# A change to a kernel

A Trainium2 kernel in raw Bass. Each change is traced through the code before it is run; then its result is given, and at the end why.

## The inputs

From the reference program:

~~~python
D_MODEL = 1024
BATCH = 1
SEQ = 1024
DEPTH = 2
N_META = 16
N_MIXERS = 2
N_CONV_LAYERS = (DEPTH + 1) // 2
N_GLA_LAYERS = DEPTH // 2
DN_ALPHA = (2 * DEPTH) ** 0.25
DN_BETA = (8 * DEPTH) ** -0.25
LN_EPS = 1e-5
RMS_EPS = 1e-6
CONV_CH = D_MODEL
CONV_TAPS = 31
CONV_IN = 3 * CONV_CH
GLA_HEADS = 4
GLA_DK = D_MODEL // 2
GLA_DV = D_MODEL
GLA_HK = GLA_DK // GLA_HEADS
GLA_HV = GLA_DV // GLA_HEADS
GLA_GATE_RANK = 16
GLA_TAU = 16.0
GLA_CHUNK = 64
GLA_IN = 2 * GLA_DK + 2 * GLA_DV + GLA_GATE_RANK
DEPTH_2 = 1
D_PLE = 256
D_MIX = D_MODEL
ATTN_HEADS = 8
HEAD_DIM = 64
D_ATTN = ATTN_HEADS * HEAD_DIM
POOL_WINDOWS = (2, 4, 8, 16)
POOL_GROUPS = len(POOL_WINDOWS)
D_POOL = D_MIX - D_ATTN
POOL_CH = D_POOL // POOL_GROUPS
D_IN = 3 * D_ATTN + ATTN_HEADS + D_POOL
D_FF = int(math.ceil(8 * D_MODEL / 3 / 256) * 256)
Q_BLOCK = 128
_drawn_inputs = setup_inputs
def setup_inputs(seed=0):
    out = dict(first_inputs(seed))
    for name, value in second_inputs(seed + 1).items():
        if name != "x":
            out[name + "_2"] = value
    return out
def setup_inputs(seed=0):
    import zlib
    import numpy as np
    out = dict(_drawn_inputs(seed))
    spreads = {}
    factors = {'conv_b_in': 8.0,
     'conv_b_dw': 8.0,
     'conv_norm_g': 8.0,
     'conv_norm_b': 8.0,
     'gla_b_a': 8.0,
     'gla_norm_g': 25.161,
     'g_ple_2': 3.591,
     'conv_b_out': 2.79}
    for name, (base, spread) in spreads.items():
        noise = np.random.default_rng([zlib.crc32(name.encode()), seed]).standard_normal(out[name].shape)
        drawn = base * np.exp(spread * noise) if base else spread * noise
        out[name] = __import__('jax').numpy.asarray(drawn.astype(out[name].dtype))
    for name, factor in factors.items():
        out[name] = (out[name] * factor).astype(out[name].dtype)
    return out
~~~

## The kernel

This version passes the check below. Parts that the changes do not touch are left out, as marked.

~~~python
from contextlib import ExitStack
import concourse.bass as bass
from concourse import mybir
ALU = mybir.AluOpType
ACT = mybir.ActivationFunctionType
F32 = mybir.dt.float32
F32R = mybir.dt.float32r
I32 = mybir.dt.int32
P = 128
D = 1024
SEQ = 1024
META = 16
T = META + SEQ
KT = D // P
NX = SEQ // P
HALF = 512
TAPS = 31
# ... lines 18 to 21 left out
RMS_EPS = 1e-6
UNIT = 256
GH, GK, GV = 4, 128, 256
TAU = 16.0
# ... lines 26 to 50 left out
def after(eng, sem, value, base=0):
    if value > 0:
        eng.wait_ge(sem, base + value)
def hybrid_block(nc, I, out):
    ctx = ExitStack()
    with ctx:
# ... lines 57 to 131 left out
        v6 = at("v6", [P, NX, HALF], W0)
# ... lines 133 to 139 left out
        mix_ss = at("mix_ss", [P, NX, 2], C0 + 1600)
        sums_bc = at("sums_bc", [P, HALF], Z0 + 32768)
        sums_rep = at("sums_rep", [P, HALF], Z0 + 32768 + 2048)
# ... lines 143 to 175 left out
        PS = ctx.enter_context(nc.psum_tensor("PS", [P, 8, 512], F32))
# ... lines 177 to 218 left out
        def load_unit(sp, u):
# ... lines 220 to 239 left out
            elif u < U_AV:
                src = unit_src(I["w_in_2"][0], 3 * HALF + AH + (u - U_AU) * UNIT)
            elif u < U_FFN:
                src = unit_src(I["w_in_2"][0], 2 * HALF + (u - U_AV) * UNIT)
# ... lines 244 to 255 left out
        def unit_high(act, u, slot):
            buf, ready, _ = raw_of(u)
            act.wait_ge(ready, raw_count(u))
            nc.scalar.copy(wh[slot][:], buf[:]).then_inc(unit_hi, 1)
# ... lines 260 to 280 left out
        def channel_part(h, l, t, chunks, c, bank, x=(xh, xl)):
# ... lines 282 to 285 left out
        def channel_tile(h, l, t, chunks, bank, x=(xh, xl)):
# ... lines 287 to 291 left out
        def dense_split(act_of, w_of, bank):
            return products([act_of(k) + w_of(k) for k in range(KT)], [(0, HALF), (HALF, HALF)], lambda c, cn: PS[:, bank + c, :])
        def dense_stage(act_of, w_of, bank, first=False, last=False):
            for k in range(KT):
                for half in range(2):
                    ins = nc.tensor.matmul(PS[:, bank + half, :], act_of(k), w_of(k)[:, half * HALF:(half + 1) * HALF],
                                           start=first and k == 0, stop=last and k == KT - 1)
# ... lines 299 to 337 left out
        def inputs_scalar(act):
            for t, (c0, n) in enumerate(TILES):
                act.wait_ge(turned, t + 1)
                nc.scalar.copy(xh[:, :, c0:c0 + n], blocks(4 + 2 * (t % 2))[:, :, 0:n]).then_inc(part_hi, 1)
# ... lines 342 to 370 left out
        def out_of_banks(eng_op, dst, bank, width=352, cols=T):
# ... lines 372 to 377 left out
        def conv_chunk_left(act, tile, c):
# ... lines 379 to 381 left out
            bias = lambda r, k: conv_vec[:, k, TAPS + 3 + r:TAPS + 4 + r]
            act.wait_ge(conv_tile, 3 * tile + c + 1)
            if u >= 8:
# ... lines 385 to 387 left out
                ins = nc.scalar.activation(silu_z[:, k, c0:c0 + cn], src, ACT.Silu, bias=bias(2, k))
            elif t == 0:
                ins = nc.scalar.activation(glu[:, u, PAD + c0:PAD + c0 + cn], src, ACT.Identity, bias=bias(0, u))
            else:
                after(act, glu_ready, u - 1)
                ins = nc.scalar.activation(gate_part[u % 2][:, c0:c0 + cn], src, ACT.Sigmoid, bias=bias(1, u))
            ins.then_inc(conv_left, 1)
        def conv_in_scalar(act):
            def scale_tap(n):
# ... lines 397 to 400 left out
                nc.scalar.activation(tap_part[n % 3][:], glu[:, k, VEC_TAPS + j:VEC_TAPS + j + T], ACT.Copy, scale=w).then_inc(tap_scaled, 1)
# ... lines 402 to 441 left out
        def conv_vector(dve):
            dve.wait_ge(pads_ready, 1)
            half = VEC_TAPS // 2
            acc = [PS[:].rearrange("p b n -> p (b n)")[:, 3 * HALF + e * T:3 * HALF + (e + 1) * T] for e in range(2)]
# ... lines 446 to 493 left out
        def conv_norm_vector(dve):
# ... lines 495 to 498 left out
            def normalise(c):
# ... lines 500 to 502 left out
                dve_own.step(dve, nc.vector.reciprocal(rstd, rstd))
# ... lines 504 to 534 left out
        def conv_norm_scalar(act):
# ... lines 536 to 539 left out
            def deviation(c):
                c0, cn = CHUNKS3[c]
                act.wait_ge(var_ready, c + 1)
                nc.scalar.activation(conv_std[:, c0:c0 + cn], PS[:, 3 + c, 0:cn], ACT.Sqrt, bias=LN_EPS).then_inc(std_ready, 1)
            def silu(c):
                act.wait_ge(conv_normed, c + 1)
                for k in range(KT):
                    x = fine(c)[:, k, :]
                    nc.scalar.activation(x, x, ACT.Silu, bias=conv_vec[:, k, TAPS + 2:TAPS + 3],
                                         scale=conv_vec[:, k, TAPS + 1:TAPS + 2]).then_inc(conv_silu, 1)
            def high(c):
                c0, cn = CHUNKS4[c]
                act.wait_ge(conv_gated, c + 1)
                nc.scalar.copy(xh[:, :, c0:c0 + cn], fine(c)).then_inc(gated_hi, 1)
# ... lines 554 to 599 left out
        def conv_out_tensor(pe):
# ... lines 601 to 607 left out
            dense_stage(lambda k: xh[:, k, 0:P], lambda k: of_slots(CO_SLOTS, k)[0], 0, first=True)
# ... lines 609 to 638 left out
        def layer_norm_rows(dve, x, n, count, gain, shift):
            for h in range(2):
                last = nc.vector.bn_stats(STATS[0:n, h * 6:(h + 1) * 6], x[0:n, h * HALF:(h + 1) * HALF])
# ... lines 642 to 647 left out
            dve_own.step(dve, nc.vector.reciprocal(RSTD[0:n, :], STD[0:n, :]))
# ... lines 649 to 672 left out
        def conv_out_scalar(act):
            def high(t):
                c0, n = TILES[t]
                act.wait_ge(turned, H1 + t + 1)
                nc.scalar.copy(xh[:, :, c0:c0 + n], blocks(6)[:, :, 0:n]).then_inc(part_hi, 1)
            for t, (c0, n) in enumerate(TILES):
                act.wait_ge(row_var, t + 1)
                nc.scalar.activation(STD[0:n, :], VAR[0:n, :], ACT.Sqrt, bias=LN_EPS).then_inc(row_std, 1)
# ... lines 681 to 764 left out
        def gla_in_scalar(act):
            act.wait_ge(conv_gated, len(CHUNKS4))
            act.wait_ge(dense_done, 9)
            for i in range(8):
                act.wait_ge(gqk_tile, i + 1)
                scale = GK ** -0.5 if i < GH else 1.0
                out_of_banks(lambda o, x: nc.scalar.activation(o, x, ACT.Copy, scale=scale), qk[:, i, :], 3 * (i % 2))\
                    .then_inc(gqk_left, 1)
            act.wait_ge(gqk_tile, 9)
            out_of_banks(lambda o, x: nc.scalar.copy(o, x[0:32]), a1[0:32, :], 0).then_inc(gqk_left, 1)
            soft_parts(act, 0)
            decays(act, 0)
            for h in range(GH):
                for t, (c0, n) in enumerate(TILES):
# ... lines 779 to 781 left out
                    nc.scalar.copy(dst, PS[0:n, 3 + q % 3, 0:GV]).then_inc(gv_left, 1)
# ... lines 783 to 836 left out
        def r_products(pe, c, first, end):
            cols = slice(TILES[c][0], TILES[c][0] + P)
            for n in range(first, end):
# ... lines 840 to 895 left out
        def copy_keys(act, c):
# ... lines 897 to 899 left out
            nc.scalar.copy(k_rows[0:n].rearrange("p h t -> p (h t)"), PS[0:n, 0, :]).then_inc(k_rows_done, 1)
        def soft_parts(act, c):
# ... lines 902 to 907 left out
            act_own.step(act, nc.scalar.activation(x, x, ACT.Exp, scale=-1.0))
            nc.scalar.activation(x, x, ACT.Ln, bias=1.0).then_inc(soft_ready, 1)
        def decays(act, c):
# ... lines 911 to 913 left out
            for h in range(GH):
                last = nc.scalar.activation(k_decayed[:, h, 0:n], decay[:, h, 0:n], ACT.Exp,
                                            bias=chunk_sum(c)[:, h:h + 1], scale=-1 / TAU)
# ... lines 917 to 919 left out
        def factors(act, c, g):
            act.wait_ge(arg_ready, 2 * (c - 1) + g + 1)
            nc.scalar.activation(ARGS[g][:], ARGS[g][:], ACT.Exp, scale=1 / TAU).then_inc(arg_exp, 1)
        def gla_scalar(act):
            for c, (c0, n) in enumerate(TILES):
                if 0 < c < NX:
                    copy_keys(act, c)
                if c > 0:
                    nc.scalar.activation(q_decayed[:], decay[:], ACT.Exp, scale=1 / TAU).then_inc(qdec_exp, 1)
# ... lines 929 to 940 left out
                if c > 0:
# ... lines 942 to 947 left out
                    nc.scalar.copy(v_rows[:, c - 1, :], banks(1, 2)).then_inc(o_kept, 1)
# ... lines 949 to 1065 left out
        def gla_gate_scalar(act):
            act.wait_ge(o_kept, NX)
            nc.scalar.activation(SS_O, SS_O, ACT.Sqrt, scale=1 / GV, bias=RMS_EPS).then_inc(rstd_own, 1)
# ... lines 1069 to 1080 left out
        def gla_gate_vector(dve):
# ... lines 1082 to 1085 left out
            dve_own.step(dve, nc.vector.reciprocal(SS_O, SS_O))
# ... lines 1087 to 1139 left out
        def gla_out_tensor(pe):
# ... lines 1141 to 1153 left out
            dense_stage(lambda k: xh[:, k, 0:P], lambda k: of_slots(GO_SLOTS, k)[0], 0, first=True)
# ... lines 1155 to 1179 left out
        def gla_out_scalar(act):
            def high(j):
                act.wait_ge(turned, N5 + j + 1)
                nc.scalar.copy(xh[:, :, j * P:(j + 1) * P], blocks(6)).then_inc(part_hi, 1)
            def gla_high(j):
                act.wait_ge(gla_turned, j + 1)
                nc.scalar.copy(xh[:, :, j * P:(j + 1) * P], blocks(4)).then_inc(gla_hi, 1)
            gla_high(0)
            for j in range(NX):
# ... lines 1189 to 1191 left out
                nc.scalar.activation(STD, VAR, ACT.Sqrt, bias=LN_EPS).then_inc(row_std, 1)
# ... lines 1193 to 1196 left out
                nc.scalar.activation(stat[:, 17:18], stat[:, 16:17], ACT.Sqrt, scale=1 / D, bias=RMS_EPS).then_inc(h2_std, 1)
# ... lines 1198 to 1201 left out
        def gla_out_vector(dve):
# ... lines 1203 to 1212 left out
            for j in range(NX):
# ... lines 1214 to 1225 left out
                dve_own.step(dve, nc.vector.reciprocal(stat[:, 18:19], stat[:, 17:18]))
# ... lines 1227 to 1242 left out
        def attn_in_sync(sp):
            sp.dma_start(f_raw[:], I["w_in_2"][0][:, 3 * HALF:3 * HALF + AH].rearrange("(k p) n -> p k n", p=P)).then_inc(f_in, 16)
# ... lines 1245 to 1260 left out
            own.step(pool, nc.gpsimd.tensor_copy(fh[:], f_pad[:]))
            own.step(pool, nc.gpsimd.tensor_tensor(fl[:], f_pad[:], fh[:].bitcast(F32), ALU.subtract))
            own.step(pool, nc.gpsimd.memset(causal[:], 0.0))
            own.step(pool, nc.gpsimd.affine_select(out=causal[:], in_=causal[:], compare_op=ALU.is_ge, fill=MASKED, base=0,
                                             pattern=[[-1, P]], channel_multiplier=1))
            for u in range(U_AQK + 2, U_FFN):
                before = u - 2
                pool.wait_ge(in6_tile, 2 * (before - U_AQK + 1) + (before >= U_AU))
                split_unit(pool, u, (u + 1) % 2)
        def attn_in_tensor(pe):
            for n in range(1, 4):
                pe.wait_ge(unit_ready, U_AQK + n + 1)
                for t in range(2):
                    pe.wait_ge(in6_left, 2 * n + t + 1)
                    slot = (n + 1) % 2
                    channel_tile(wh[slot], wl[slot], t, CHUNKS2, 2 * t).then_inc(in6_tile, 1)
            pe.wait_ge(f_split, 4)
            pe.wait_ge(in6_left, N_QK + 1)
            channel_tile(fh, fl, 0, CHUNKS2, 0).then_inc(in6_tile, 1)
            for slot in range(2):
                pe.wait_ge(unit_ready, U_AU + slot + 1)
                for t in range(2):
                    q = N_QK + 1 + 2 * slot + t
                    pe.wait_ge(in6_left, q + 1)
                    channel_tile(wh[1 - slot], wl[1 - slot], t, CHUNKS2, 2 * (q % 2)).then_inc(in6_tile, 1)
            for slot in range(2):
                pe.wait_ge(unit_ready, U_AV + slot + 1)
                for j in range(NX):
                    q = slot * NX + j
                    pe.wait_ge(v6_left, q + 1)
                    token_tile(1 - slot, j * P, 4 + j % 4).then_inc(v6_tile, 1)
        def attn_in_scalar(act):
            act.wait_ge(dense_done, Y5 + NX)
            for i in range(N_QK):
                act.wait_ge(in6_tile, i + 1)
                nc.scalar.activation(aqk[:, i, :], banks(2 * (i % 2), 2), ACT.Copy, scale=-AD ** -0.5 if i < 4 else 1.0)\
                    .then_inc(in6_left, 1)
            act.wait_ge(f_in, 32)
            act.wait_ge(in6_tile, N_QK + 1)
            nc.scalar.activation(f_soft[:], banks(0, 2)[0:AH, :], ACT.Abs, bias=B_F).then_inc(f_abs, 1)
            act.wait_ge(f_abs, 1)
            act_own.step(act, nc.scalar.activation(f_soft[:], f_soft[:], ACT.Exp, scale=-1.0))
            nc.scalar.activation(f_soft[:], f_soft[:], ACT.Ln, bias=1.0).then_inc(f_soft_ready, 1)
            act.wait_ge(in6_left, 2 + N_QK + 1)
            for g in range(4):
                q = N_QK + 1 + g
                act.wait_ge(in6_tile, q + 1)
                nc.scalar.copy(pool_u[:, g, :], banks(2 * (q % 2), 2)).then_inc(in6_left, 1)
            act.wait_ge(unit_ready, U_FFN)
            for q in range(2 * NX):
                half, j = divmod(q, NX)
                act.wait_ge(v6_tile, q + 1)
                nc.scalar.copy(v6[:, j, half * UNIT:(half + 1) * UNIT], PS[:, 4 + j % 4, 0:UNIT]).then_inc(v6_left, 1)
        def attn_in_vector(dve):
            nc.vector.memset(stat[:, 90:91], 0.0).then_inc(in6_left, 2)
            nc.vector.memset(stat[:, 91:92], 0.0).then_inc(v6_left, 4)
            for t in range(16):
                nc.vector.memset(inv_count[:, t:t + 1], 1.0 / (t + 1)).then_inc(count_ready, 1)
            dve.wait_ge(f_abs, 1)
            dve_own.step(dve, nc.vector.tensor_scalar(f_logit[:], banks(0, 2)[0:AH, :], B_F, 0.0, ALU.add, ALU.min))
            nc.vector.memset(stat[:, 89:90], 0.0).then_inc(in6_left, 1)
            dve.wait_ge(f_soft_ready, 1)
            nc.vector.tensor_tensor_scan(f_cum[:], f_logit[:], f_soft[:], 0.0, ALU.add, ALU.subtract).then_inc(f_cum_ready, 1)
        pool_ready = sem("pool_ready")
        (score_done, score_ready, prob_ready, prob_turned, prob_left, prob_kept, pv_done) = (
            sem(s) for s in ("score_done", "score_ready", "prob_ready", "prob_turned", "prob_left", "prob_kept", "pv_done"))
        mask_done, sq_added = sem("mask_done"), sem("sq_added")
        tail_pe, tail_act, tail_dve = sem("tail_pe"), sem("tail_act"), sem("tail_dve")
        SPREAD, POOLED, SUMMED = 1, 2, 3
        SPREAD_LEFT, SQUARED, SS_LEFT = 1, 2, 3
        SUMS, ATTN_LEFT, POOL_LEFT = 1, 2, 3
        def of_turn(turn, part):
            return 3 * turn + part
        LAST_SUM = of_turn(NX, 1)
        def summed_at(turn):
# ... lines 1336 to 1344 stand in the diff
        PAIRS = STEPS // 2
        SPLIT = STEPS - AH
        PER = AH // 2
        def step(s):
            turn, h = divmod(s, AH)
            return NX - 1 - turn, turn, h
        def row_of(turn):
            return NX - 1 - turn
        def first_blocks(i):
            return (i + 2) // 2
        def low_score(s):
            return stat[:, 56 + s % 4:57 + s % 4]
        def row_sums(turn):
            return stat[:, 60 + 8 * (turn % 2):68 + 8 * (turn % 2)]
        def block_cols(i):
            return slice(i * P, (i + 1) * P)
        def quarter(bank):
            return PS[:, bank, :].rearrange("p (k q) -> p k q", k=4)
        def turn_at(p, k):
            turn = p // PER - 1
            return turn if p % PER == k and 0 <= turn < NX else None
        def square_sums(pe, turn):
            pe.wait_ge(sq_added, turn + 1)
            pe.wait_ge(tail_dve, of_turn(min(turn + 1, NX - 1), POOL_LEFT))
            for e in range(2):
                c0 = 4 * (turn % 2) + 2 * e
                last = nc.tensor.matmul(PS[:, 7, c0:c0 + 2], sq_sum[:, e, :], ones_mean[:, 0:2], start=True, stop=True)
            last.then_inc(tail_pe, 1)
        ROW_TERMS = [(e, k, m) for e in range(2) for k in range(4 * e, 4 * e + 4) for m in range(3)]
        def half_bank(q, e):
            return 2 * ((2 * q + e) % 3)
        def mix_product(q, e, k, m, half):
            x = (xl7 if m == 2 else xh7)[:, k, block_cols(row_of(q))]
            cols = slice(half * HALF, (half + 1) * HALF)
            out = PS[:, half_bank(q, e) + half, :]
            begin, end = k == 4 * e and m == 0, k == 4 * e + 3 and m == 2
            if m == 1 and k >= 4:
                return nc.tensor.matmul(out.rearrange("p (c n) -> p c n", c=4), x, mo_l_v6[:, 4 * half:4 * half + 4, k - 4, :], start=begin, stop=end)
            w = mo_l_pool if m == 1 else mo_h
            return nc.tensor.matmul(out, x, w[:, k, cols], start=begin, stop=end)
        def attn_tensor(pe):
            pe.wait_ge(f_split, 4 + 2)
            pe.wait_ge(in6_left, N_QK + 7)
            pe.wait_ge(v6_left, 4 + 2 * NX)
            def scores(p):
                i, _, h0 = step(2 * p)
                after(pe, score_ready, 2 * p)
                n, k = (i + 1) * P, h0 // 2
                for c0 in range(0, n, 512):
                    cn = min(512, n - c0)
                    for e in range(2):
                        rows = slice(e * AD, (e + 1) * AD)
                        ins = nc.tensor.matmul(PS[:, 2 * e + c0 // 512, 0:cn], aqk[rows, k, i * P:(i + 1) * P],
                                               aqk[rows, 4 + k, c0:c0 + cn], start=True, stop=True)
                        if c0 + cn == n:
                            ins.then_inc(score_done, 1)
            def turn_probs(s):
                i, _, _ = step(s)
                a = first_blocks(i)
                pe.wait_ge(prob_ready, s + 1)
                after(pe, prob_left, s)
                after(pe, prob_kept, min(s, SPLIT))
                for kb in range(i + 1):
                    b = kb if kb < a else 4 + kb - a
                    last = nc.tensor.transpose(blocks(4)[:, b, :], score[s % 4][:, block_cols(kb)], ident[:])
                last.then_inc(prob_turned, 1)
            def values(p):
                i, turn, h0 = step(2 * p)
                pe.wait_ge(prob_left, 2 * p + 2)
                pe.wait_ge(prob_kept, min(2 * p + 2, SPLIT))
                if h0 == 0 and turn > 0:
                    pe.wait_ge(tail_dve, of_turn(turn - 1, ATTN_LEFT))
                for kb in range(i + 1):
                    for e in range(2):
                        h = h0 + e
                        ins = nc.tensor.matmul(PS[e * AD:(e + 1) * AD, 6, block_cols(h0 // 2)], v6[:, kb, h * AD:(h + 1) * AD],
                                               prob_t[(2 * p + e) % 4][:, block_cols(kb)], start=kb == 0, stop=kb == i)
                        if kb == i:
                            ins.then_inc(pv_done, 1)
            def spread(turn):
                pe.wait_ge(tail_dve, of_turn(turn, SUMS))
                if turn > 0:
                    pe.wait_ge(tail_dve, of_turn(turn - 1, POOL_LEFT))
                if turn > 1:
                    pe.wait_ge(tail_act, of_turn(turn - 1, SS_LEFT))
                for k in range(4):
                    last = nc.tensor.matmul(quarter(7)[:, k, :], sums_rep[:, block_cols(k)], ident[:], start=True, stop=True)
                last.then_inc(tail_pe, 1)
            def pooled(turn):
                if turn == 0:
                    pe.wait_ge(gain_in, G6 + 64)
                    pe.wait_ge(pool_ready, 4)
                pe.wait_ge(tail_act, of_turn(turn, SPREAD_LEFT))
                for g in range(4):
                    last = nc.tensor.matmul(quarter(7)[:, g, :], w_pool[:, g, :], pool_u[:, g, block_cols(row_of(turn))],
                                            start=True, stop=True)
                last.then_inc(tail_pe, 1 if turn > 0 else 2)
            for p in range(PAIRS + 2):
                if p < PAIRS:
                    scores(p)
                if p in FILL_AT:
                    if p == FILL_AT[0]:
                        pe.wait_ge(w_low, 4)
                        pe.wait_ge(x_low, 1)
                    n = 2 * (p - FILL_AT[0])
                    for e, k, m in ROW_TERMS[n:n + 2]:
                        mix_product(0, e, k, m, 1)
                if 1 <= p <= PAIRS:
                    turn_probs(2 * p - 2)
                if p >= 2:
                    values(p - 2)
                if 1 <= p <= PAIRS:
                    turn_probs(2 * p - 1)
                if turn_at(p, 0) is not None:
                    spread(turn_at(p, 0))
                if turn_at(p, 1) is not None:
# ... lines 1461 to 1472 stand in the diff
            return (mo_l_pool[:, :, block_cols(c)], slice(0, 4)), (mo_l_v6[:, c, :, :], slice(4, KT))
        def weights_low(eng, ops, turn):
            c = row_of(turn)
            eng.wait_ge(w_high, turn + 1)
            after(eng, w_low, turn)
            eng.wait_ge(pv_done, (turn + 1) * AH)
            eng.wait_ge(tail_pe, of_turn(turn, POOLED))
            for out, ks in w_low_blocks(c):
                ins = ops.tensor_tensor(out, w_block(mo_raw, c)[:, ks, :], w_block(mo_h, c)[:, ks, :].bitcast(F32), ALU.subtract)
            ins.then_inc(w_low, 1)
        def attn_scalar(act):
            def probs(s):
                i, turn, h = step(s)
                act.wait_ge(score_ready, s + 1)
                if h == 0 and turn > 1:
                    act.wait_ge(tail_dve, of_turn(turn - 2, SUMS))
                x = score[s % 4][:, 0:(i + 1) * P]
                nc.scalar.activation(x, x, ACT.Exp, scale=-1.0, bias=low_score(s), accum_out=row_sums(turn)[:, h:h + 1])\
                    .then_inc(prob_ready, 1)
            def leave(s):
                i, _, _ = step(s)
                n = first_blocks(i) * P
                act.wait_ge(prob_turned, s + 1)
                after(act, pv_done, 2 * (s // 2 - 1))
                nc.scalar.copy(prob_t[s % 4][:, 0:n], PS[:, 4, 0:n]).then_inc(prob_left, 1)
            def keep_spread(turn):
                act.wait_ge(tail_pe, of_turn(turn, SPREAD))
                if turn > 0:
                    act.wait_ge(tail_dve, of_turn(turn - 1, ATTN_LEFT))
                nc.scalar.copy(sums_bc[:], PS[:, 7, :]).then_inc(tail_act, 1)
            def squares(turn):
                act.wait_ge(tail_dve, of_turn(turn, POOL_LEFT))
                after(act, sq_added, turn)
                nc.scalar.activation(mix_sq[:], mix_t[:, :, block_cols(row_of(turn))], ACT.Square).then_inc(tail_act, 1 if turn > 0 else 2)
            def mix_high(turn):
                cols = block_cols(row_of(turn))
                act.wait_ge(tail_dve, of_turn(turn, POOL_LEFT))
                act.wait_ge(score_ready, (turn + 1) * AH)
                nc.scalar.copy(xh7[:, :, cols], mix_t[:, :, cols]).then_inc(x_high, 1)
            def weights_high(turn):
                if turn == 0:
                    act.wait_ge(pool_ready, W_SCALED)
                act.wait_ge(score_done, (turn + 1) * AH)
                nc.scalar.copy(w_block(mo_h, row_of(turn)), w_block(mo_raw, row_of(turn))).then_inc(w_high, 1)
            for p in range(PAIRS + 1):
                if p >= 1:
                    leave(2 * p - 2)
                if p < PAIRS:
                    probs(2 * p)
                    probs(2 * p + 1)
                if p >= 1:
                    leave(2 * p - 1)
                if p == PAIRS:
                    weights_high(NX - 1)
                if turn_at(p, 0) is not None:
                    keep_spread(turn_at(p, 0))
                if turn_at(p, 2) is not None:
                    squares(turn_at(p, 2))
                if turn_at(p, 3) is not None:
                    mix_high(turn_at(p, 3))
                    if turn_at(p, 3) > 0:
                        keep_sums(act, turn_at(p, 3) - 1)
                if p in W_HIGH_AT:
                    weights_high(W_HIGH_AT[p])
            squares(NX - 1)
            mix_high(NX - 1)
        def attn_vector(dve):
            dve.wait_ge(cum_in, 16)
            def reduce(s):
                i, _, h = step(s)
                n = (i + 1) * P
                dve.wait_ge(score_done, s + 1)
                dve.wait_ge(mask_done, s + 1)
                after(dve, prob_turned, s - 3)
# ... lines 1547 to 1556 left out
            def sums(turn):
                dve.wait_ge(prob_ready, (turn + 1) * AH)
                if turn > 0:
                    dve.wait_ge(tail_pe, of_turn(turn - 1, SPREAD))
                dve_own.step(dve, nc.vector.reciprocal(row_sums(turn), row_sums(turn)))
                nc.vector.tensor_copy(sums_rep[:].rearrange("p (h d) -> p h d", h=AH),
                                      row_sums(turn).rearrange("p (h o) -> p h o", o=1).broadcast_to([P, AH, AD])).then_inc(tail_dve, 1)
            def leave(turn):
                cols = block_cols(row_of(turn))
                dve.wait_ge(tail_act, of_turn(turn, SPREAD_LEFT))
                dve.wait_ge(pv_done, (turn + 1) * AH)
                nc.vector.tensor_tensor(mix_t[:, 0:4, cols], quarter(6), sums_bc[:].rearrange("p (k q) -> p k q", k=4), ALU.mult)\
                    .then_inc(tail_dve, 1)
                dve.wait_ge(tail_pe, of_turn(turn, POOLED))
                nc.vector.tensor_tensor(mix_t[:, 4:8, cols], quarter(7),
                                        pool_gain[:].rearrange("p (k o) -> p k o", o=1).broadcast_to([P, 4, P]), ALU.mult)\
                    .then_inc(tail_dve, 1)
# ... lines 1574 to 1589 left out
        def attn_pool(pool):
# ... lines 1591 to 1608 left out
            def add_squares(turn):
                x = mix_sq[:].rearrange("p (e k) q -> p e k q", e=2)
                pool.wait_ge(tail_act, of_turn(turn, SQUARED))
                own.step(pool, nc.gpsimd.tensor_tensor(x[:, :, 0:2, :], x[:, :, 0:2, :], x[:, :, 2:4, :], ALU.add))
                if turn > 0:
                    pool.wait_ge(tail_pe, summed_at(turn - 1))
                nc.gpsimd.tensor_tensor(sq_sum[:], x[:, :, 0, :], x[:, :, 1, :], ALU.add).then_inc(sq_added, 1)
            def mix_low(turn):
                cols = block_cols(row_of(turn))
                pool.wait_ge(x_high, turn + 1)
                pool.wait_ge(tail_act, of_turn(turn, SQUARED))
                nc.gpsimd.tensor_tensor(xl7[:, :, cols], mix_t[:, :, cols], xh7[:, :, cols].bitcast(F32), ALU.subtract).then_inc(x_low, 1)
            for s in range(AH, STEPS):
                i, turn, h = step(s)
                pool.wait_ge(score_ready, s - AH + 1)
                x = cum_bc[:, h, block_cols(i)]
                nc.gpsimd.tensor_tensor(x, x, causal[:], ALU.add).then_inc(mask_done, 1)
                if turn == 1:
                    if h == 0:
                        pool.wait_ge(matrix_in, 16)
                        pool.wait_ge(gain_in, G6 + 64)
                    w = mo_raw[:, h, :]
                    nc.gpsimd.tensor_tensor(w, w, mix_gain[:, h:h + 1].broadcast_to([P, D]), ALU.mult).then_inc(pool_ready, 1)
                if h == 5 and turn >= 2:
                    add_squares(turn - 2)
                if s in X_LOW_AT:
                    mix_low(X_LOW_AT[s])
                if s in W_LOW_AT:
                    weights_low(pool, nc.gpsimd, W_LOW_AT[s])
            mix_low(5)
            add_squares(NX - 2)
            mix_low(6)
            add_squares(NX - 1)
            mix_low(7)
        (ff_tile, y7_std, h3_done, h3_std, n7_done) = (
            sem(s) for s in ("ff_tile", "y7_std", "h3_done", "h3_std", "n7_done"))
        attn_half, attn_half_left = sem("attn_half"), sem("attn_half_left")
        def attn_sync(sp):
            sp.wait_ge(pool_ready, 4)
            for half, name in enumerate(("g_attn_grp_2", "g_pool_grp_2")):
                sp.dma_start(mix_gain[:, 4 * half:4 * half + 4], I[name][0].rearrange("(k p) -> p k", p=P), allow_slow_non_contiguous=True).then_inc(gain_in, 16)
            sp.dma_start(pool_gain[:], I["pool_scale_2"][0].rearrange("(k p) -> p k", p=P), allow_slow_non_contiguous=True).then_inc(gain_in, 16)
            sp.dma_start(w_pool[:], I["w_pool_2"][0].rearrange("g c d -> c g d")).then_inc(gain_in, 16)
        def mix_out_sync(sp):
            sp.wait_ge(v6_tile, 2 * NX)
            sp.dma_start(mo_raw[:], I["w_out_2"][0].rearrange("(k p) n -> p k n", p=P)).then_inc(matrix_in, 16)
            sp.wait_ge(pv_done, STEPS)
            for s in range(2):
                sp.dma_start(rows7[s][:], row_tile(h2_rows, row_of(s))).then_inc(rows_in[s], 16)
            load_unit(sp, U_FFN)
            sp.wait_ge(sq_added, NX)
            for s, name in enumerate(("g_mix_post_2", "g_ffn_pre_2")):
                sp.dma_start(gain7[s][:], bcast_row(I[name][0], D)).then_inc(gain_in, 16)
            for j in range(NX):
                s = j % 2
                sp.wait_ge(h3_done, j + 1)
                sp.dma_start(row_tile(h3_rows, row_of(j)), rows7[s][:]).then_inc(rows_out[s], 16)
                if j == 2:
                    load_unit(sp, U_FFN + 1)
                if j + 2 < NX:
                    sp.wait_ge(rows_out[s], H3_OUT[s] + 16 * (j // 2 + 1))
                    sp.wait_ge(n7_done, j + 1)
                    sp.dma_start(rows7[s][:], row_tile(h2_rows, row_of(j + 2))).then_inc(rows_in[s], 16)
            for s in range(2):
                sp.wait_ge(rows_out[s], H3_OUT[s] + 64)
        def mix_out_tensor(pe):
            def turn(j):
                pe.wait_ge(n7_done, j + 1)
                after(pe, part_lo, j, N7)
                turn_row(normed7[j % 2], P, 6).then_inc(turned, 1)
            def mix_products(q, e, halves=(0, 1)):
                for k in range(4 * e, 4 * e + 4):
                    for m in range(3):
                        for half in halves:
                            ins = mix_product(q, e, k, m, half)
                return ins
            pe.wait_ge(x_low, 2)
# ... lines 1686 to 1692 stand in the diff
            pe.wait_ge(w_low, NX)
# ... lines 1694 to 1700 stand in the diff
                if j > 1:
# ... lines 1702 to 1707 stand in the diff
            pe.wait_ge(unit_ready, U_FFN + 1)
            pe.wait_ge(part_lo, N7 + 4)
            pe.wait_ge(dense_left, Y7 + 7)
            part(1, 1)
            turn(NX - 2)
            pe.wait_ge(dense_left, Y7 + 8)
            part(0, 1)
            turn(NX - 1)
            pe.wait_ge(part_lo, N7 + NX)
            part(0, 0).then_inc(ff_tile, 1)
            part(1, 0).then_inc(ff_tile, 1)
            pe.wait_ge(attn_half_left, NX)
        def mix_out_scalar(act):
# ... lines 1721 to 1732 stand in the diff
                after(act, turned, j - 1, N7)
                act_own.step(act, nc.scalar.activation(normed7[j % 2][:], scaled7[j % 2][:], ACT.Square, accum_out=stat[:, 0:1]))
                nc.scalar.activation(stat[:, 1:2], stat[:, 0:1], ACT.Sqrt, scale=1 / D, bias=RMS_EPS).then_inc(y7_std, 1)
                act.wait_ge(h3_done, j + 1)
                act_own.step(act, nc.scalar.activation(normed7[j % 2][:], rows7[j % 2][:], ACT.Square, accum_out=stat[:, 16:17]))
                nc.scalar.activation(stat[:, 17:18], stat[:, 16:17], ACT.Sqrt, scale=1 / D, bias=RMS_EPS).then_inc(h3_std, 1)
                if j >= 2:
                    high(j - 2)
                if j in (1, 3):
                    act.wait_ge(w_low, NX)
                    unit_high(act, U_FFN + j // 2, j // 2)
# ... lines 1744 to 1751 stand in the diff
                dve.wait_ge(part_hi, N7 + j + 1)
                nc.vector.tensor_tensor(xl7[:, :, cols], blocks(6), xh7[:, :, cols].bitcast(F32), ALU.subtract)\
                    .then_inc(part_lo, 1)
            for j in range(NX):
# ... lines 1756 to 1762 stand in the diff
                dve_own.step(dve, nc.vector.reciprocal(stat[:, 2:3], stat[:, 1:2]))
                dve_own.step(dve, nc.vector.scalar_tensor_tensor(out=y[:], in0=y[:], scalar=stat[:, 2:3], in1=gain7[0][:],
                                                                 op0=ALU.mult, op1=ALU.mult))
                x = rows7[j % 2]
                dve.wait_ge(rows_in[j % 2], ROWS7 + 16 * (j // 2 + 1))
                nc.vector.tensor_tensor(x[:], x[:], y[:], ALU.add).then_inc(h3_done, 1)
                if j >= 2:
                    low(j - 2)
                dve.wait_ge(h3_std, j + 1)
# ... lines 1772 to 1777 stand in the diff
            for j in (1, 3):
                unit_low(pool, U_FFN + j // 2, j // 2)
        (gate_left, up_left, ff_hi, ff_lo, dn_tile, dn_left, acc_zero) = (
            sem(s) for s in ("gate_left", "up_left", "ff_hi", "ff_lo", "dn_tile", "dn_left", "acc_zero"))
        HALVES = 2 * NX
        def ffn_sync(sp):
            sp.wait_ge(dense_done, Y7 + NX)
            for u in range(U_FFN + 2, U_END):
                load_unit(sp, u)
        def ffn_pool(pool):
            pool.wait_ge(dense_done, Y7 + NX)
            nc.gpsimd.memset(ff_acc[:], 0.0).then_inc(acc_zero, 1)
            for g in range(1, FGROUPS):
                pool.wait_ge(ff_tile, g * 4 - 2)
                split_unit(pool, u_gate(g), 0)
                pool.wait_ge(ff_tile, g * 4)
                split_unit(pool, u_gate(g) + 1, 1)
                after(pool, dn_tile, (g - 1) * HALVES)
                split_unit(pool, u_down(g - 1), 2)
            pool.wait_ge(ff_tile, 4 * FGROUPS)
            split_unit(pool, u_down(FGROUPS - 1), 0)
            for q in range(2, 4):
                ple_low(pool, nc.gpsimd, q).then_inc(matrix_lo, 1)
        def ffn_tensor(pe):
            def gate_up(g, gate_unit):
                x = (xh7, xl7)
                tile = lambda slot, t, bank: channel_tile(wh[slot], wl[slot], t, CHUNKS2, bank, x).then_inc(ff_tile, 1)
                first = isinstance(g, int)
                if not first:
                    pe.wait_ge(unit_ready, gate_unit + 1)
                    pe.wait_ge(up_left, g * 2)
                    tile(0, 0, 0)
                    pe.wait_ge(gate_left, g * 2)
                    tile(0, 1, 2)
                pe.wait_ge(unit_ready, gate_unit + 2)
                if not first:
                    pe.wait_ge(up_left, g * 2 - 1)
                tile(1, 0, 4)
                pe.wait_ge(gate_left, g * 2 + 1)
                tile(1, 1, 0)
            def down(g, b, down_unit, slot=2):
                pe.wait_ge(unit_ready, down_unit + 1)
                pe.wait_ge(ff_lo, g * 2 + 2)
                for j in range(NX):
                    cols = slice(j * P, (j + 1) * P)
                    for half in range(2):
                        pe.wait_ge(dn_left, g * HALVES + (2 * j + half + 1))
                        n = slice(half * HALF, (half + 1) * HALF)
                        products([(ffh[b][:, f, cols], ffl[b][:, f, cols], wh_rows[slot][:, f, n], wl_rows[slot][:, f, n]) for f in range(2)],
                                 [(0, HALF)], lambda c, cn: PS[:, 6 + half, :]).then_inc(dn_tile, 1)
            gate_up(0, u_gate(0))
            with pe.Fori(0, FGROUPS // 2) as i:
                gate_up(i * 2 + 1, i * 6 + u_gate(1))
                down(i * 2, 0, i * 6 + u_down(0))
                gate_up(i * 2 + 2, i * 6 + u_gate(2))
                down(i * 2 + 1, 1, i * 6 + u_down(1))
            turn_p(pe)
            down(FGROUPS - 1, 0, u_down(FGROUPS - 1), 0)
        def ffn_scalar(act):
            def group(g, b):
                for t in range(2):
                    act.wait_ge(ff_tile, g * 4 + t + 1)
                    nc.scalar.activation(ff_silu[:, t, :], banks(2 * t, 2), ACT.Silu).then_inc(gate_left, 1)
                for t in range(2):
                    act.wait_ge(up_left, g * 2 + t + 1)
                    nc.scalar.copy(ffh[b][:, t, :], ff_prod[t][:]).then_inc(ff_hi, 1)
            for s in range(2):
                act.wait_ge(rows_out[s], H3_OUT[s] + 64)
            group(0, 0)
            with act.Fori(0, FGROUPS // 2) as i:
                group(i * 2 + 1, 1)
                group(i * 2 + 2, 0)
            act.wait_ge(matrix_in, W9 + 16)
            for q in range(4):
                if q == 2:
                    act.wait_ge(dn_tile, (FGROUPS - 1) * HALVES)
                nc.scalar.copy(ple_h[:, 2 * q:2 * q + 2, :], ple_raw[:, 2 * q:2 * q + 2, :]).then_inc(matrix_hi, 1)
# ... lines 1855 to 1858 left out
        def ffn_vector(dve):
# ... lines 1860 to 1869 left out
            def add_down(g, first, last):
                for q in range(first, last):
                    j, half = divmod(q, 2)
                    dve.wait_ge(dn_tile, g * HALVES + q + 1)
                    x = ff_acc[:, j, half * HALF:(half + 1) * HALF]
# ... lines 1875 to 1927 left out
        def final_tensor(pe):
            def embed(j):
                after(pe, e_n, j)
                for k in range(2):
                    for half in range(2):
                        last = nc.tensor.matmul(PS[:, 6 + half, :], p_t[:, k, j * P:(j + 1) * P],
                                                w_ple_proj[:, k, half * HALF:(half + 1) * HALF], start=k == 0, stop=k == 1)
# ... lines 1935 to 1946 left out
            dense_stage(lambda k: act9h[0][:, k, :], lambda k: ple_h[:, k, :], 0, first=True)
# ... lines 1948 to 1962 left out
        def final_scalar(act):
            act.wait_ge(p_turned, 1)
            act.wait_ge(ff_lo, 2 * FGROUPS)
            nc.scalar.copy(p_t[:].rearrange("p k t -> p (k t)"), banks(0, 4)).then_inc(p_ready, 1)
            act.wait_ge(matrix_lo, M9 + 4)
            def ff_norm(j):
# ... lines 1969 to 1971 left out
                nc.scalar.activation(stat[:, 1:2], stat[:, 0:1], ACT.Sqrt, scale=1 / D, bias=RMS_EPS).then_inc(ff_std, 1)
            def high(j):
                act.wait_ge(h4_turned, j + 1)
                after(act, dense_done, j - 1, Y9)
                nc.scalar.copy(act9h[j % 2][:], blocks(4)).then_inc(act9_hi, 1)
            def embed_norm(j):
# ... lines 1978 to 1980 left out
                nc.scalar.activation(stat[:, 4:5], stat[:, 3:4], ACT.Sqrt, scale=1 / D, bias=RMS_EPS).then_inc(e_std, 1)
# ... lines 1982 to 1995 left out
        def final_vector(dve):
            dve.wait_ge(gain_in, G9 + 48)
            def ff_norm(j):
                dve.wait_ge(ff_std, j + 1)
                dve_own.step(dve, nc.vector.reciprocal(stat[:, 2:3], stat[:, 1:2]))
# ... lines 2001 to 2006 left out
            def embed_norm(j):
                dve.wait_ge(e_std, j + 1)
                after(dve, gated9, j)
                dve_own.step(dve, nc.vector.reciprocal(stat[:, 5:6], stat[:, 4:5]))
# ... lines 2011 to 2124 left out
~~~

## The check

Each version is built for the chip and then run in the instruction-level simulator with its race detector on. The run must end, and the outputs must be finite and agree with the reference within bounds. A version can fail by a data race, a semaphore race, a deadlock, NaN or inf, wrong values, a read of memory that it has not written, or a refusal by the build. The simulator fills memory that was never written with NaN and refuses most reads of bytes that still belong to an earlier tile.

## Change 1, to the kernel above

~~~diff
--- before.py
+++ after.py
@@ -1336,9 +1336,9 @@
             return of_turn(turn + 1, SUMMED) if turn < NX - 1 else LAST_SUM
         w_high, w_low, x_high, x_low = (sem(s) for s in ("w_high", "w_low", "x_high", "x_low"))
         W_SCALED = 4 + KT
-        MIX_STD, MIX_RSTD = LAST_SUM + 1, of_turn(NX, 0) + 1
+        MIX_STD, MIX_RSTD = [LAST_SUM, LAST_SUM + 2], [of_turn(NX, 0) + 1, of_turn(NX, 0) + 2]
         W_HIGH_AT = {10: 0, 11: 1, 13: 2, 17: 3, 21: 4, 25: 5, 29: 6}
-        W_LOW_AT = {26: 0, 30: 1, 34: 2, 44: 3}
+        W_LOW_AT = {28: 0, 32: 1, 36: 2, 44: 3}
         X_LOW_AT = {8 * t + 24: t for t in range(5)}
         FILL_AT = range(20, 32)
         STEPS = NX * AH
@@ -1461,12 +1461,10 @@
                     pooled(turn_at(p, 1))
                 if turn_at(p, 2) is not None and turn_at(p, 2) > 0:
                     square_sums(pe, turn_at(p, 2) - 1)
-        def square_cols(turn, n):
+        def keep_sums(act, turn):
+            act.wait_ge(tail_pe, summed_at(turn))
             c0 = 4 * (turn % 2)
-            return PS[:, 7, c0:c0 + 4 * n].rearrange("p (t e o) -> p t e o", t=n, o=2)[:, :, :, 0]
-        def keep_sums(act, turn, n=1):
-            act.wait_ge(tail_pe, summed_at(turn + n - 1))
-            nc.scalar.copy(mix_ss[:, turn:turn + n, :], square_cols(turn, n)).then_inc(tail_act, n)
+            nc.scalar.copy(mix_ss[:, turn, :], PS[:, 7, c0:c0 + 4].rearrange("p (e o) -> p e o", o=2)[:, :, 0]).then_inc(tail_act, 1)
         def w_block(x, c):
             return x[:, :, block_cols(c)]
         def w_low_blocks(c):
@@ -1686,7 +1684,6 @@
             pe.wait_ge(prob_kept, SPLIT)
             mix_products(1, 0, (1,))
             square_sums(pe, NX - 2)
-            square_sums(pe, NX - 1)
             pe.wait_ge(score_ready, STEPS)
             pe.wait_ge(prob_left, STEPS)
             pe.wait_ge(w_high, NX)
@@ -1694,7 +1691,8 @@
             mix_products(0, 0, (0,)).then_inc(attn_half, 1)
             mix_products(0, 1, (0,)).then_inc(dense_done, 1)
             mix_products(1, 0, (0,)).then_inc(attn_half, 1)
-            pe.wait_ge(tail_act, LAST_SUM)
+            pe.wait_ge(tail_act, of_turn(NX - 1, SS_LEFT))
+            square_sums(pe, NX - 1)
             for j in range(1, NX):
                 pe.wait_ge(x_low, j + 1)
                 after(pe, dense_left, j - 1, Y7)
@@ -1702,6 +1700,8 @@
                     mix_products(j, 0).then_inc(attn_half, 1)
                 pe.wait_ge(attn_half_left, j)
                 mix_products(j, 1).then_inc(dense_done, 1)
+                if j == 2:
+                    pe.wait_ge(tail_act, MIX_STD[1])
                 if j >= 2:
                     turn(j - 2)
             part = lambda t, c: channel_part(wh[0], wl[0], t, CHUNKS2, c, 2 * t, (xh7, xl7))
@@ -1721,12 +1721,17 @@
             def high(j):
                 act.wait_ge(turned, N7 + j + 1)
                 nc.scalar.copy(xh7[:, :, block_cols(row_of(j))], blocks(6)).then_inc(part_hi, 1)
-            keep_sums(act, NX - 2, 2)
-            act.wait_ge(tail_act, LAST_SUM)
-            nc.scalar.activation(mix_ss[:], mix_ss[:], ACT.Sqrt, scale=D / HALF, bias=RMS_EPS).then_inc(tail_act, 1)
+            def deviations(first, end):
+                keep_sums(act, end - 1)
+                act.wait_ge(tail_act, MIX_STD[end - NX + 1] - 1)
+                x = mix_ss[:, first:end, :]
+                nc.scalar.activation(x, x, ACT.Sqrt, scale=D / HALF, bias=RMS_EPS).then_inc(tail_act, 1)
+            deviations(0, NX - 1)
             for j in range(NX):
+                if j == 1:
+                    deviations(NX - 1, NX)
                 act.wait_ge(attn_half, j + 1)
-                act.wait_ge(tail_dve, MIX_RSTD)
+                act.wait_ge(tail_dve, MIX_RSTD[j == NX - 1])
                 after(act, h3_done, j - 1)
                 nc.scalar.activation(scaled7[j % 2][:], banks(half_bank(j, 0), 2), ACT.Copy, scale=mix_ss[:, j, 0:1]).then_inc(attn_half_left, 1)
                 act.wait_ge(dense_left, Y7 + j + 1)
@@ -1744,8 +1749,10 @@
             high(NX - 2)
             high(NX - 1)
         def mix_out_vector(dve):
-            dve.wait_ge(tail_act, MIX_STD)
-            nc.vector.reciprocal(mix_ss[:], mix_ss[:]).then_inc(tail_dve, 1)
+            def inverses(first, end):
+                dve.wait_ge(tail_act, MIX_STD[end - NX + 1])
+                nc.vector.reciprocal(mix_ss[:, first:end, :], mix_ss[:, first:end, :]).then_inc(tail_dve, 1)
+            inverses(0, NX - 1)
             dve.wait_ge(gain_in, G7 + 32)
             def low(j):
                 cols = block_cols(row_of(j))
@@ -1756,7 +1763,7 @@
                 y = scaled7[j % 2]
                 dve.wait_ge(dense_done, Y7 + j + 1)
                 dve.wait_ge(attn_half_left, j + 1)
-                dve.wait_ge(tail_dve, MIX_RSTD)
+                dve.wait_ge(tail_dve, MIX_RSTD[j == NX - 1])
                 nc.vector.scalar_tensor_tensor(out=y[:], in0=banks(half_bank(j, 1), 2), scalar=mix_ss[:, j, 1:2], in1=y[:],
                                                op0=ALU.mult, op1=ALU.add).then_inc(dense_left, 1)
                 dve.wait_ge(y7_std, j + 1)
@@ -1772,6 +1779,8 @@
                 dve_own.step(dve, nc.vector.reciprocal(stat[:, 18:19], stat[:, 17:18]))
                 nc.vector.scalar_tensor_tensor(out=normed7[j % 2][:], in0=rows7[j % 2][:], scalar=stat[:, 18:19],
                                                in1=gain7[1][:], op0=ALU.mult, op1=ALU.mult).then_inc(n7_done, 1)
+                if j == 1:
+                    inverses(NX - 1, NX)
             low(NX - 2)
             low(NX - 1)
         def mix_out_pool(pool):
~~~

### Trace

**Step 1. The hunks, in order.**
- H1: `MIX_STD` and `MIX_RSTD` become two-element lists. `W_LOW_AT` moves turns 0, 1, 2 from s = 26, 30, 34 to 28, 32, 36; turn 3 stays at 44.
- H2: `square_cols` goes; `keep_sums` copies one turn, four columns of bank 7 into `mix_ss[:, turn, :]`, +1 on `tail_act`.
- H3, H4: on TensorE `square_sums(pe, NX - 1)` moves behind the turn-0 products and a wait on `tail_act`.
- H5: at j == 2, before `turn(0)`, TensorE waits `tail_act >= MIX_STD[1]`.
- H6: ScalarE does `deviations(0, 7)` first and `deviations(7, 8)` at the top of j == 1; the `tail_dve` wait is indexed.
- H7 to H9: VectorE does `inverses(0, 7)` first and `inverses(7, 8)` at the end of j == 1; its `tail_dve` wait is indexed.

**Step 2. Numbers on `tail_act`.** NX = 8, AH = 8, PER = 4, PAIRS = 32. `LAST_SUM = of_turn(8, 1)` = 25, so `MIX_STD` = [25, 27]. ScalarE: `keep_spread(0)` gives 1 and `squares(0)` adds 2, giving 3. Turn 1: spread 4, squares 5, `keep_sums(0)` 6. Turn 6 occupies p = 28 to 31, and `keep_sums(5)` at p = 31 gives 21. `keep_spread(7)` at p = 32 gives 22; `squares(7)` after the loop gives 23.

Then `deviations(0, 7)`: `keep_sums(6)` gives 24, the wait is `MIX_STD[7 - 8 + 1] - 1` = 24, and Sqrt gives 25 = `MIX_STD[0]`. `deviations(7, 8)`: the copy gives 26, the wait is 27 - 1 = 26, and Sqrt gives 27 = `MIX_STD[1]`. All increments come from ScalarE, so each count names one instruction.

**Step 3. Numbers on `tail_pe` and `tail_dve`.** TensorE: `spread(0)` 1, `pooled(0)` +2 gives 3, then three per turn; `square_sums(5)` at p = 30 gives 21. `spread(7)` at p = 32 gives 22, `pooled(7)` at p = 33 gives 23, `square_sums(6)` 24, `square_sums(7)` 25. `summed_at(6)` = 24 and `summed_at(7)` = 25, which are what the two `keep_sums` calls await. VectorE ends turn 7 at 24; the two reciprocals give 25 and 26, equal to `MIX_RSTD`. `MIX_RSTD[j == NX - 1]` is index 0 for j = 0 to 6 and 1 for j = 7.

**Step 4. Does anything collide in bank 7?** `square_sums(6)` writes columns 0 to 3 and `square_sums(7)` columns 4 to 7. The Trainium skill's PSUM page makes a collision a matter of bank and quadrant, not address, so the ScalarE read of columns 0 to 3 must finish before the second write. The line `pe.wait_ge(tail_act, of_turn(NX - 1, SS_LEFT))` waits for 24, attached to exactly that copy. VectorE's read of `quarter(7)` in `leave(7)` is covered by the `tail_dve` wait for 24 inside `square_sums`. The `start=True` clear leaves no open group damaged, since each sum is one matmul.

The next writer is `turn(0)`, whose target 6 is read back as `blocks(6)`, shaped like 8 blocks of 128 columns, therefore banks 6 and 7. It is issued at j = 2 after `pe.wait_ge(tail_act, MIX_STD[1])`, that is 27, beyond `keep_sums(7)` at 26. The j loop's products use `half_bank` 0, 2 or 4 plus `half`, thus banks 0 to 5 only. The bank is ordered.

**Step 5. Is `mix_ss` ordered between engines?** VectorE inverts `mix_ss[:, 0:7, :]` after 25. ScalarE later writes `mix_ss[:, 7, :]`, which is other bytes (56 to 63 of a 64-byte row). Sqrt over 0:7 reads turn 6 after waiting for 24, and turns 0 to 5 carry lower counts of the same engine. `inverses(7, 8)` waits for 27. The scale reads for j = 0 to 6 need 25 and for j = 7 need 26, on both ScalarE and VectorE. Each of the 16 columns gets one Sqrt and one reciprocal, so no value is processed twice.

**Step 6. Can the engines lock?** ScalarE at j = 1 waits for `tail_pe` 25. TensorE reaches `square_sums(7)` after `w_high`, `w_low`, the turn-0 products and `tail_act` 24; ScalarE gives 24 before j = 0, needing only `tail_pe` 24 from `square_sums(6)`. `square_sums(7)` needs `sq_added` 8. GpSimd's `add_squares(7)` needs `tail_act` 23 and `tail_pe` 24, both earlier. ScalarE's j = 0 needs VectorE j = 0, which needs `dense_done` from the product issued before `square_sums(7)`, and `gain_in`, which the DMA queue loads after `sq_added` 8. No edge comes back.

VectorE at the end of j = 1 waits for 27, which ScalarE gives at the start of its j = 1; `attn_half_left` 2 already follows it. TensorE at j = 2 waits for 27 after `mix_products(2, 1)`, which itself needed `attn_half_left` 2. These waits close without a cycle. The lines that raise `w_low` from 4 to 8 are left out; the printed `weights_low` awaits nothing above `POOLED`.

**Step 7. The moved `W_LOW_AT`.** At s = 28 GpSimd issues the mask first, then needs `w_high` 1 (p = 10), `pv_done` 8 and `tail_pe` 2. At s = 32 `mix_low(1)` comes first (x_high 2, from p = 11), then `weights_low(1)`: `w_high` 2 at p = 11, `pv_done` 16. At s = 36, turn 2 needs `w_high` 3 at p = 13 and `pv_done` 24 from `values(11)` at p = 13; scores to step 27 suffice, with masks already at 37. TensorE at p = 20 waits for `w_low` 4, still made at s = 44, where `score_ready` 37 (pair 18) is needed. The guards inside `weights_low` are unchanged, so the bytes stay protected.

**Step 8. What did the old, stronger wait protect?** ScalarE formerly held `tail_pe` 25 before writing `scaled7[0]` and `normed7[0]`. Now j = 0 starts at 24, so GpSimd's `add_squares(7)` and the read of `sq_sum` by `square_sums(7)` may still be running. Could `scaled7[0]` share bytes with `mix_sq` or `sq_sum`? Those addresses are left out. `gain7` waits for `sq_added`, which hints that it, rather than `scaled7`, takes over `mix_sq`. No printed line shows an overlap. `rows7` and `gain7` keep their own waits.

**Step 9. Legality.** `PS[:, 7, c0:c0 + 4]` rearranged and indexed gives [P, 2], matching `mix_ss[:, turn, :]`. ScalarE reads fp32 PSUM and VectorE works in SBUF; both are permitted.

**Step 10. Weighing.** Counts, bank 7 and the wait graph close as far as printed lines show; the lines that raise `w_low` from 4 to 8 are left out. The riskiest new access is the late read of bank 7 by `keep_sums(7)` against `turn(0)`, closed by `pe.wait_ge(tail_act, MIX_STD[1])`. What remains is an unseen overlap of `scaled7[0]` or `normed7[0]` with the square buffers, which would be a data race. The forecast is a pass.

Verdict before the run: it passes the check (chance of passing: 80 in 100).

### Result

The version passed the check. It also gave the right result on a Trainium2 chip.

## Why change 1 passed

A near version failed with a data race:

~~~text
PsumBankConflict: PSUM bank conflict (core 0): PE WRITE(PS) and the earlier Activation READ(PS) both use PSUM bank 7, partitions 0-31, and nothing orders them: the earlier instruction is Activation instruction #679 and engine PE is only synchronized with Activation instructions through #677.
Prior Instruction I-12261 : ACT TensorCopy wait:S[tail_pe]>=24 out=[dt.float32@mix_ss_142_set+12:[[16, 128], [1, 2]]] in=[dt.float32@PS_set+3584:[[4096, 128], [2, 2]]]  update:S[tail_act]++1
[cut]
~~~

From that version to this one:

~~~diff
--- before.py
+++ after.py
@@ -1692,4 +1692,5 @@
             mix_products(0, 1, (0,)).then_inc(dense_done, 1)
             mix_products(1, 0, (0,)).then_inc(attn_half, 1)
+            pe.wait_ge(tail_act, of_turn(NX - 1, SS_LEFT))
             square_sums(pe, NX - 1)
             for j in range(1, NX):
~~~

The place most easily broken is PSUM bank 7. `keep_sums(act, NX - 2)`, called from `deviations(0, NX - 1)`, has ScalarE read columns 0 and 2 of the bank, while `square_sums(pe, NX - 1)`, now issued later, has TensorE write columns 4 to 7 of the same bank. The columns differ, but the Trainium skill's PSUM page states that a collision goes by bank and quadrant, not by address; the message reports the same rule for bank 7, partitions 0-31.

The line that orders the two is `pe.wait_ge(tail_act, of_turn(NX - 1, SS_LEFT))`. It waits for 24, which the `keep_sums` copy of turn 6 itself raises.

The near version lacks only that line. Its message shows the Activation copy with `wait:S[tail_pe]>=24`, reading `PS_set+3584` (7 × 512, column 0 of bank 7) into `mix_ss_142_set+12` (turn 6), and a later PE write that knows Activation only through #677, while the copy is #679. The writing instruction is cut from the message, but with the one differing line it is very likely `square_sums(pe, NX - 1)`.

The next writer of the bank, `turn(0)`, is held by `pe.wait_ge(tail_act, MIX_STD[1])`, which is 27, after the second copy at 26.

The trace in hindsight. The forecast was right. Step 4 decided it: it names the bank rule, the two accesses and the wait for 24, and the near version confirms exactly that pair's danger. The counts in steps 2 and 3 recount correctly: 24, 25, 26 and 27 on `tail_act`, 24 and 25 on `tail_pe`, 25 and 26 on `tail_dve`.

Step 1 is inexact in one place: `keep_sums` copies two columns of bank 7 per turn, not four, since `[:, :, 0]` picks columns 0 and 2 of the four, as the message's `[2, 2]` pattern shows; step 4's "columns 0 to 3" is loose in the same way, and nothing in the forecast rests on it. Step 8 rested on left-out addresses and guessed from `gain7`; the pass settles that no race was found there in the simulator. Step 6 left the later `w_low` increments unseen; the pass settles that they arrive.

To carry over. When a PSUM write is moved behind or beside another engine's read of the same bank, check for a wait on that read's own completion increment or on a later one that covers it, even where the columns differ.
